# A change to a kernel

A Trainium2 kernel in raw Bass. Each change is traced through the code before it is run; then its result is given, and at the end why.

## The inputs

From the reference program:

~~~python
D_MODEL = 1024
BATCH = 1
SEQ = 1024
DEPTH = 2
DEC_BATCH = 8
DEC_SEQ = 1
PAST_LEN = 1024
PAGE_SIZE = 128
GROUP_W = D_MODEL // 4
EPS = 1e-6
NEG_BIG = -1e30
LRU_W = GROUP_W
LRU_BLOCKS = 4
LRU_BD = LRU_W // LRU_BLOCKS
CONV_W = 4
LRU_C = 8.0
ATT_HEADS = 4
ATT_KV_HEADS = 2
ATT_GROUPS = ATT_HEADS // ATT_KV_HEADS
HEAD_DIM = GROUP_W // ATT_HEADS
ROT_DIM = HEAD_DIM // 4
ROPE_THETA = 500000.0
WINDOW = 128
HG_HEADS = 4
HG_DK = GROUP_W // HG_HEADS
HG_DV = GROUP_W // HG_HEADS
ML_HEADS = 4
ML_D = GROUP_W // ML_HEADS
CHUNK = 64
D_FF = 4 * D_MODEL
PLE_DIM = 256
IN_SIZES = (LRU_W, LRU_W,
            ATT_HEADS * HEAD_DIM, ATT_KV_HEADS * HEAD_DIM, ATT_KV_HEADS * HEAD_DIM,
            GROUP_W, GROUP_W, GROUP_W, GROUP_W,
            GROUP_W, GROUP_W, GROUP_W, GROUP_W, ML_HEADS, ML_HEADS)
D_IN = sum(IN_SIZES)
SPLIT_IDX = tuple(int(v) for v in np.cumsum(IN_SIZES)[:-1])
kernel_name = 'hybrid_rglru_swa_hgrn2_mlstm_step'
F32 = jnp.float32
~~~

The reference program's inputs, by name, type and shape:

~~~text
x_prompt: float32 [1, 1024, 1024]
x_sample: float32 [8, 1, 1024]
p_prompt: float32 [2, 1, 1024, 256]
p_sample: float32 [2, 8, 1, 256]
state_rglru_h: float32 [2, 8, 256]
state_rglru_conv: float32 [2, 8, 3, 256]
cache_swa_k: float32 [2, 8, 128, 2, 64]
cache_swa_v: float32 [2, 8, 128, 2, 64]
state_hgrn_s: float32 [2, 8, 4, 64, 64]
state_mlstm_c: float32 [2, 8, 4, 64, 64]
state_mlstm_n: float32 [2, 8, 4, 64]
state_mlstm_m: float32 [2, 8, 4]
norm1_g: float32 [2, 1024]
w_in: float32 [2, 1024, 3080]
conv_w: float32 [2, 4, 256]
conv_b: float32 [2, 256]
lru_wr: float32 [2, 4, 64, 64]
lru_br: float32 [2, 256]
lru_wi: float32 [2, 4, 64, 64]
lru_bi: float32 [2, 256]
lru_lam: float32 [2, 256]
q_norm_g: float32 [2, 64]
k_norm_g: float32 [2, 64]
attn_sinks: float32 [2, 4]
hgrn_gamma: float32 [2, 256]
hgrn_norm_g: float32 [2, 64]
mlstm_ib: float32 [2, 4]
mlstm_fb: float32 [2, 4]
mlstm_norm_g: float32 [2, 64]
w_out: float32 [2, 1024, 1024]
norm2_g: float32 [2, 1024]
w_up: float32 [2, 1024, 4096]
w_down: float32 [2, 4096, 1024]
w_ple_gate: float32 [2, 1024, 1024]
w_ple_proj: float32 [2, 256, 1024]
~~~

## The kernel

This version passes the check below. Parts that the changes do not touch are left out, as marked.

~~~python
from contextlib import ExitStack
import numpy as np
import concourse.bass as bass
from concourse import mybir
ALU = mybir.AluOpType
ACT = mybir.ActivationFunctionType
AX_X = mybir.AxisListType.X
F32 = mybir.dt.float32
F32R = mybir.dt.float32r
U32 = mybir.dt.uint32
P = 128
LAYERS, SEQ, DEC, D, D_FF, PLE = 2, 1024, 8, 1024, 4096, 256
T = SEQ + DEC
TT = T // 3
KT = D // P
CH = 128
NC = SEQ // CH
NLEV = 7
NEG = -1e30
# ... lines 20 to 26 stand in the diff
            dq0=10, dq1=11, cq0=0, cq1=1, cf0=2, cf1=3, cg0=6, cg1=7, dk0=16, dk1=17, do0=18, do1=19)
VT_COL = dict(bv=0, ci0=128, ci1=256, dv0=384, dv1=512)
N_WIN, N_OUT, N_FF, N_PLE = len(WIN), KT, FF_STEPS * 8, KT + 2
# ... lines 30 to 32 left out
C_ID, C_ONE, C_BLK, C_ROT, C_MD, C_MP, C_MC, C_EYE, C_LEV = 0, 128, 256, 384, 512, 640, 768, 896, 960
C_SEL = C_LEV + NLEV * 64
N_CONST = C_SEL + 2 * P
_sizes = dict(g1=8, g2=8, cw=8, cb=2, br=2, bi=2, lam=2, qg=1, kg=1, hg=1, mg=1, gam=4, lm=1, sink=4,
              sinkc=1, ib=1, fb=1, wr=256, wi=256, conv=48, h0=16, n0=16, m0=8)
# ... lines 38 to 41 left out
_sizes = dict(convp=6, convs=48, hp=2, hs=16, np=2, ns=16, mp=1, ms=8)
OC, N_SO = {}, 0
for _n, _s in _sizes.items():
    OC[_n] = N_SO
# ... lines 46 to 52 stand in the diff
        o += [('attn', c)] + fill[c]
    o += [('sattn', 0), ('job', 15), ('sattn', 1), ('job', 16), ('sattn', 2), ('job', 17), ('job', 18), ('hprep', 0),
          ('job', 19), ('hsample', 0), ('job', 20), ('job', 21), ('hsample', 1), ('job', 22), ('hdiag', 0)]
    fill = {1: [('job', 23)], 3: [('job', 24)], 4: [('mprep', 0)], 5: [('mprep', 1)],
# ... lines 57 to 63 left out
def build(nc, x_in, consts, rope_in, par_in, w_in, p_in, kc_in, vc_in, hs_in, cs_in,
          y_out, so_out, kv_out, kc_out, vc_out, hp_out, cp_out, hs_out, cs_out):
    with ExitStack() as ctx:
# ... lines 67 to 70 left out
        def sb(name, shape, dt=F32, stack=ctx):
            return stack.enter_context(nc.sbuf_tensor(name, shape, dt))
        sems = []
        pj = ctx.enter_context(nc.psum_tensor("pj", [P, 3, 512], F32))
        pm = ctx.enter_context(nc.psum_tensor("pm", [P, 5, 512], F32))
        res = sb("res", [P, KT, T])
# ... lines 77 to 79 left out
        small = sb("small", [P, 2 * T])
# ... lines 81 to 84 left out
        nrm, sqr = small[:, 0:T], small[:, T:2 * T]
# ... lines 86 to 89 left out
        with ExitStack() as proj:
            n_hi, n_lo = sb("n_hi", [P, KT, T], F32R, proj), sb("n_lo", [P, KT, T], F32R, proj)
        with ExitStack() as rows_mem:
            mrow = sb("mrow", [P, 2 * KT, T], stack=rows_mem)
        inter, em = mrow[:, 6:8, :], mrow[:, KT + 6:KT + 8, :]
        with ExitStack() as ff:
            hid_hi, hid_lo = (sb(n, [P, FF_TILES, T], F32R, ff) for n in ("hid_hi", "hid_lo"))
        ple_out = sb("ple_out", [P, 2 * FF_TILES, T])
        relu, hsq = sb("relu", [P, 2, T]), sb("hsq", [P, 2, T])
        ple_hi, ple_lo = sb("ple_hi", [P, 2, T], F32R), sb("ple_lo", [P, 2, T], F32R)
        ple_raw, ple_proj, ple_sig = hsq, ple_out[:, 0:4, :], ple_out[:, 4, :]
        with ExitStack() as mixer:
            ext = sb("ext", [P, 12, T], stack=mixer)
            vt = sb("vt", [P, NC, 640], stack=mixer)
        m_hi, m_lo = sb("m_hi", [P, KT, T], F32R), sb("m_lo", [P, KT, T], F32R)
        def slot(a, n=1):
            t = res[:, a:a + n, :] if a < KT else ext[:, a - KT:a - KT + n, :]
            return t if n > 1 else t[:, 0, :]
        def flat(a, n=1):
            return (res[:, a:a + n, :] if a < KT else ext[:, a - KT:a - KT + n, :]).rearrange("p a t -> p (a t)")
        def pc(name, i=0, n=1):
            return par[:, PC[name] + i:PC[name] + i + n]
        def oc(name, i=0, n=1):
            return so[:, OC[name] + i:OC[name] + i + n]
        ident, ones, blk = cst[:, 0:P], cst[:, C_ONE:C_ONE + P], cst[:, C_BLK:C_BLK + P]
        rot, mask_d = cst[:, C_ROT:C_ROT + P], cst[:, C_MD:C_MD + P]
        eye, sel = cst[:, C_EYE:C_EYE + 64], cst[:, C_SEL:C_SEL + 2 * P]
        three = "p (a t) -> p a t"
        pm3 = pm[:, 0:3, 0:TT]
# ... lines 119 to 122 left out
        ev = [sem(f"ev{t}") for t in range(3)]
        cst_ld, par_ld, rope_ld, w_nx = (sem(n) for n in ("cst_ld", "par_ld", "rope_ld", "w_nx"))
        h_ld, ff_l3 = [sem("h_ld0"), sem("h_ld1")], sem("ff_l3")
        smp_ld, st_ld, ple_ld = sem("smp_ld"), sem("st_ld"), sem("ple_ld")
        mix_mm, mix_ev = sem("mix_mm"), sem("mix_ev")
        n1, n2 = ([sem(f"n{i}_" + n) for n in ("sq", "add", "mm", "rs")] for i in (1, 2))
# ... lines 129 to 132 left out
        conv_v, lru_a, lru_v = sem("conv_v"), sem("lru_a"), sem("lru_v")
        rope_a, rope_r, rope_v = sem("rope_a"), sem("rope_r"), sem("rope_v")
# ... lines 135 to 154 left out
        late = ([hi_made, lo_made, par_ld, w_nx, ple_ld, ch_a, ch_v, ch_g, ff_r, ff_q, ff_h, ff_l, ff_l3, ph, pl, pv,
                 r_h, r_l, so_st] + w_ld + mm + ev + n1)
# ... lines 157 to 160 left out
        n0 = [sem("n0_" + n) for n in ("sq", "add", "mm", "rs")]
# ... lines 162 to 172 left out
        early = vt[:, :, 0:CH]
        n_st = early[:, 6:8, :]
        def level(l):
            if l < 4:
                return early[:, 2 * l:2 * l + 2, :]
            return (c_st[:] if l == 4 else pc('wr', (l - 5) * 256, 256).rearrange("p (j t) -> p j t", j=2))
# ... lines 179 to 181 left out
            return v[:, :, :, 0, :], v[:, :, :, 1, :]
        GROUPS = ((0, 1), (2, 3, 4, 5), (6,))
        def sm_half(h):
# ... lines 185 to 190 stand in the diff
        def NORM_LO(k):
            mine = k in DVE_LO
            return (nrm_lo_v if mine else nrm_lo), sum((x in DVE_LO) == mine for x in range(k + 1))
        block = ctx.enter_context(nc.Block())
        @block.sync
        def _(sp):
# ... lines 197 to 206 left out
            with sp.Fori(0, LAYERS) as l:
# ... lines 208 to 211 left out
                sp.dma_start(slot(18, 2), rope_in).then_inc(rope_ld, 16)
# ... lines 213 to 240 left out
        def _(pe):
            def unit(par_j, k0, nk, hi, lo, u, first_waits=None, vals=None, tail=0):
                for ks in ((range(nk),) if not tail else (range(nk - tail), range(nk - tail, nk))):
                    for t in range(3):
                        if ks[0] == 0 and (vals is not None or u):
                            pe.wait_ge(ev[t], u if vals is None else vals)
                        cols = slice(t * TT, (t + 1) * TT)
                        for k in ks:
                            if first_waits is not None and t == 0:
                                first_waits(k)
                            ws = slice((k0 + k) * P, (k0 + k + 1) * P)
                            wh, wl = w_hi[:, par_j, ws], w_lo[:, par_j, ws]
                            pe.matmul(pj[:, t, 0:TT], wh, hi[:, k, cols], start=(k == 0), stop=False)
                            pe.matmul(pj[:, t, 0:TT], wh, lo[:, k, cols], start=False, stop=False)
                            last = pe.matmul(pj[:, t, 0:TT], wl, hi[:, k, cols], start=False, stop=(k == nk - 1))
# ... lines 256 to 266 stand in the diff
                    last = pe.matmul(pm[:, t, 0:TT], ones, nrm[:, t * TT:(t + 1) * TT], start=True, stop=True)
                last.then_inc(sems[2], 1)
            def norm_tile(k):
                pe.wait_ge(*NORM_LO(k))
            def job(j):
# ... lines 272 to 274 left out
            def rows(i):
# ... lines 276 to 281 left out
                    last = pe.matmul(pm[:, 4, c * 8:c * 8 + 4], slot(6)[32:36, c * CH:(c + 1) * CH],
                                     ident[32:36, 32:36], is_transpose=True, start=True, stop=True)
                last.then_inc(rows_t, 1)
# ... lines 285 to 299 stand in the diff
                if v == 0:
                    pe.wait_ge(rows_c, 2)
                if attn_before[v]:
# ... lines 303 to 308 left out
                        last = pe.transpose(pm[:, 4, q * P:(q + 1) * P], src[:, c * CH:(c + 1) * CH], ident)
                    last.then_inc(vt_t, 1)
            def attn(step):
# ... lines 312 to 318 stand in the diff
                    lo_k = 0 if c else CH
                    for j in range(2):
                        for hh in range(2):
                            r = slice(64 * hh, 64 * hh + 64)
# ... lines 323 to 327 left out
                if c >= 0:
# ... lines 329 to 333 left out
                    for j in range(2):
                        for hh in range(2):
                            for h in range(0 if c else 1, 2):
                                last = pe.matmul(pm[64 * hh:64 * hh + 64, 4, j * CH:(j + 1) * CH],
                                                 vt[:, c - 1 + h, 64 * hh:64 * hh + 64], pt[:, 2 * hh + j, h, :],
# ... lines 339 to 352 left out
            for what, i in ORDER:
                if what == 'vt':
# ... lines 355 to 357 left out
            def sattn(part):
# ... lines 359 to 362 left out
                if part == 0:
# ... lines 364 to 374 left out
                elif part == 1:
# ... lines 376 to 386 left out
            def hdiag(_):
                for j in range(2):
                    pe.wait_ge(sm_p, j + 1)
                    for c in range(NC):
                        last = pe.matmul(pm[:, 4, (j * NC + c) * 2:(j * NC + c) * 2 + 2], slot(7)[:, c * CH:(c + 1) * CH],
                                         blk[:, 0:P:64], start=True, stop=True)
                    last.then_inc(sm_t, 1)
            def hchunk(c):
                if c == 0:
# ... lines 396 to 398 left out
                    for t in range(3):
                        pe.wait_ge(ev[t], JOB['cq1'] + 1)
                else:
                    pe.wait_ge(hc_lv, 8 * c)
                for g, levels in enumerate(GROUPS):
# ... lines 404 to 410 left out
                    for l in levels:
# ... lines 412 to 415 left out
                        for j in range(2):
                            if l < 6:
                                out = pm[:, bank + j, :].rearrange("p (h s) -> p h s", h=2)[:, :, at:at + 64]
                                last = pe.matmul(out, el[:, j, :], q_diag[:, l % 4, j], start=True, stop=True)
                                continue
                            for hh in range(2):
                                r = slice(64 * hh, 64 * hh + 64)
# ... lines 423 to 431 left out
                for j in range(2):
                    pe.matmul(pm[:, 2, j * CH:(j + 1) * CH], h_st[:, j, :], qe[:, j, :], start=True, stop=False,
                              skip_group_check=True)
                    for hh in range(2):
                        v0 = 128 + (2 * j + hh) * 64
                        last = pe.matmul(pm[64 * hh:64 * hh + 64, 2, j * CH:(j + 1) * CH], vt[:, c, v0:v0 + 64],
# ... lines 438 to 440 left out
                for j in range(2):
                    last = pe.matmul(pm[:, 3, j * P:(j + 1) * P], ktok[:, j, :], vt[:, c, 128 + j * P:128 + (j + 1) * P],
                                     start=True, stop=True)
                last.then_inc(hc_ot, 1)
            def hsample(part):
                for n in range(2):
                    pe.wait_ge(ss_v, 2 * part + n + 1)
                    pe.matmul(pm[:, 2 * part + n, :], blk, sm_half(1 if part and not n else 0),
                              start=True, stop=True).then_inc(ss_t, 1)
            def gnorm(g, n0):
                for j in range(2):
                    pe.wait_ge(nm_a, 2 * g + j + 1)
                    mix(n0 + j, blk, slot(2 + j))
            def mprep(n):
                if n == 0:
                    for t in range(3):
                        pe.wait_ge(ev[t], N_WIN)
                rows, at = slot(8), (64 if n < 2 else 32)
                for t in range(3):
                    if n:
                        pe.wait_ge(mp_ev, 3 * (n - 1) + t + 1)
                    pe.matmul(pj[:, t, 0:TT], sel[at:at + 4, n % 2 * P:(n % 2 + 1) * P],
                              rows[at:at + 4, t * TT:(t + 1) * TT], start=True, stop=True).then_inc(mp_mm, 1)
# ... lines 464 to 469 left out
            def mchunk(step):
                q, k = slot(10, 2), slot(16, 2)
                c = step
                if c < NC:
                    cc = slice(c * CH, (c + 1) * CH)
# ... lines 475 to 487 left out
                    for j in range(2):
                        for hh in range(2):
                            r = slice(64 * hh, 64 * hh + 64)
                            last = pe.matmul(pj[:, 1 + hh, j * CH:(j + 1) * CH], k[r, j, cc], q[r, j, cc],
                                             start=True, stop=True)
# ... lines 493 to 499 stand in the diff
                c = step - 1
                if c < 0:
# ... lines 502 to 509 left out
                for n, st in enumerate((c_st, n_st)):
                    for j in range(2):
# ... lines 512 to 514 left out
                        for hh in range(2):
                            v0 = 384 + (2 * j + hh) * 64
                            lhs = ones[:, 0:64] if n else vt[:, c, v0:v0 + 64]
                            last = pe.matmul(pm[64 * hh:64 * hh + 64, b, at:at + CH], lhs, a[:, 2 * hh + j, :],
# ... lines 519 to 521 left out
                for j in range(2):
                    pe.matmul(pm[:, 3, j * P:(j + 1) * P], mc_kt[c % 2][:, j, :],
                              vt[:, c, 384 + j * P:384 + (j + 1) * P], start=True, stop=True)
# ... lines 525 to 529 left out
            def msample(piece):
                pe.wait_ge(ss_v, 6 + piece)
                if piece == 4:
                    for j in range(2):
                        last = pe.matmul(pm[:, 4, 384 + j * 8:392 + j * 8], blk, tiny[:, 16 + j * 8:24 + j * 8],
                                         start=True, stop=True)
                else:
                    last = pe.matmul(pm[:, 4, :], blk, sm_half(piece // 2), start=True, stop=True)
                last.then_inc(ss_t, 1)
            steps = dict(job=job, rows=rows, conv=lambda _: None, gate=gate, lru=lambda _: None, rope=rope,
                         vt=vtrans, attn=attn, sattn=sattn, hprep=lambda _: None, hdiag=hdiag, hchunk=hchunk, hsample=hsample,
                         hnorm=lambda _: None, mprep=mprep, mchunk=mchunk, msample=lambda _: None,
                         mnorm=lambda _: gnorm(1, 13))
            def ff_step(i, first=False):
                U0 = N_WIN + N_OUT
                for q in range(4):
                    pe.wait_ge(lo_made, i * 8 + (U0 + q + 1))
                    unit((U0 + q) % 2, 0, KT, m_hi, m_lo, 0,
# ... lines 548 to 554 stand in the diff
                    for m in range(2):
                        unit((U0 + q) % 2, 4 * m, 4, hid_hi, hid_lo, 0,
                             (lambda k: pe.wait_ge(ff_l, i * 3 + (k + 1)) if k < 3 else
# ... lines 558 to 561 left out
            norm(n0)
            pe.wait_ge(n0[3], 2)
            with pe.Fori(0, LAYERS) as l:
                for what, i in ORDER:
                    steps[what](i)
# ... lines 567 to 591 left out
        def _(act):
# ... lines 593 to 599 left out
            def take(dst, func, n, rows=slice(0, P), out_rows=None, **kw):
                for t in range(3):
                    act.wait_ge(mm[t], n)
                    o = dst[out_rows or rows, t * TT:(t + 1) * TT]
                    act.activation(o, pj[rows, t, 0:TT], func, **kw).then_inc(ev[t], 1)
            def lam():
                link(act.activation(tiny[:, 0:2], pc('lam', 0, 2), ACT.Abs))
                act.activation(tiny[:, 2:4], tiny[:, 0:2], ACT.Exp, scale=-1.0).then_inc(lam_a, 1)
                act.wait_ge(lam_v, 1)
                act.activation(tiny[:, 16:20], tiny[:, 12:16], ACT.Exp).then_inc(lam_a, 1)
                act.wait_ge(lam_v, 2)
                act.activation(tiny[:, 6:8], tiny[:, 4:6], ACT.Ln).then_inc(lam_a, 1)
            def square(sems, k):
                if k >= 2:
                    act.wait_ge(sems[1], k - 1)
                act.activation(sqr if k else nrm, res[:, k, :], ACT.Square).then_inc(sems[0], 1)
            def factor(sems):
                act.wait_ge(sems[2], 1)
                act.activation(nrm.rearrange(three, a=3), pm3, ACT.Ln, bias=EPS, scale=1.0 / D).then_inc(sems[3], 1)
                act.wait_ge(sems[3], 1)
                act.activation(nrm, nrm, ACT.Exp, scale=-0.5).then_inc(sems[3], 1)
            def operand(n):
                act.wait_ge(ev[2], N_WIN + n + 1)
                act.activation(m_hi[:, n, :], res[:, n, :], ACT.Identity, scale=pc('g2', n)).then_inc(m_h, 1)
                square(n2, n)
            kind = dict(cq0=ACT.Silu, cq1=ACT.Silu, cg0=ACT.Silu, cg1=ACT.Silu, cf0=ACT.Sigmoid, cf1=ACT.Sigmoid,
                        do0=ACT.Sigmoid, do1=ACT.Sigmoid)
            def job(j):
                name = WIN[j]
                split_hi(j + 1, j if j >= 1 else None)
                if name == 'gates':
                    for t in range(3):
                        act.wait_ge(mm[t], 1)
                        act.activation(slot(8)[0:4, t * TT:(t + 1) * TT], pj[0:4, t, 0:TT], ACT.Copy)
                        act.activation(slot(9)[0:4, t * TT:(t + 1) * TT], pj[32:36, t, 0:TT],
                                       ACT.Copy).then_inc(ev[t], 1)
                    return
                if name in ('ci0', 'ci1'):
                    act.wait_ge(rope_v, 6)
                if name in ('dv0', 'dv1', 'dq0', 'dq1'):
                    act.wait_ge(lru_v, 2)
                    act.wait_ge(rope_v, 6)
# ... lines 642 to 653 left out
                kw = dict(scale=0.125) if name in ('dk0', 'dk1') else {}
                take(slot(SLOT[name]), kind.get(name, ACT.Copy), j + 1, **kw)
                if name in ('ci0', 'ci1', 'dv0', 'dv1'):
                    act.wait_ge(ev[2], j + 1)
                    i = ('ci0', 'ci1', 'dv0', 'dv1').index(name)
                    act.activation(v_smp[:, i, :], slot(SLOT[name])[:, S0:T], ACT.Copy).then_inc(hp_a, 1)
            def rows(i):
                z = slot(9)[0:4, :]
                if i == 0:
                    act.wait_ge(rows_v, 1)
                    link(act.activation(slot(2)[0:4, :], z, ACT.Abs))
                    act.activation(slot(2)[0:4, :], slot(2)[0:4, :], ACT.Exp, scale=-1.0).then_inc(rows_a, 1)
                elif i == 1:
                    act.wait_ge(rows_v, 2)
                    act.activation(slot(5)[0:4, :], slot(3)[0:4, :], ACT.Ln).then_inc(rows_a, 1)
                elif i == 2:
                    act.wait_ge(rows_v, 5)
                    act.activation(slot(6)[32:36, 0:SEQ], slot(2)[0:4, 0:SEQ], ACT.Exp).then_inc(rows_a, 1)
                    act.activation(slot(8)[64:68, :], slot(9)[0:4, :], ACT.Exp).then_inc(rows_a, 1)
                    act.activation(slot(8)[32:36, :], slot(5)[0:4, :], ACT.Exp, scale=-1.0).then_inc(rows_a, 1)
                    act.activation(slot(8)[0:4, S0:T], slot(8)[0:4, S0:T], ACT.Exp).then_inc(rows_a, 1)
                else:
                    act.wait_ge(rows_t, 1)
                    act.activation(bw[:, :, 0, :], pm[:, 3, 0:64].rearrange("p (c e) -> p c e", c=NC)[:, :, 0:4],
# ... lines 678 to 689 stand in the diff
                act.wait_ge(lru_a, 2)
                for j in range(2):
# ... lines 692 to 713 stand in the diff
                                   pm[:, 4, :].rearrange("p (c d) -> p c d", c=4), ACT.Copy).then_inc(vt_c, 1)
            def attn(step):
                c = step
                if c == 0:
                    act.wait_ge(rope_v, 6)
                    act.dma_start(kv_out[l][:, 0, :], slot(16)[:, SEQ - CH:SEQ]).then_inc(kv_st, 16)
                    act.wait_ge(ev[2], JOB['bv'] + 1)
                    act.dma_start(kv_out[l][:, 1, :], slot(17)[:, SEQ - CH:SEQ]).then_inc(kv_st, 16)
                    act.wait_ge(lru_v, 2)
# ... lines 723 to 726 left out
                if c < NC:
# ... lines 728 to 730 left out
                    for i in range(4):
                        act.activation(sc[:, i, lo_k:], sc[:, i, lo_k:], ACT.Exp, bias=tiny[:, b + i:b + i + 1],
                                       accum_out=tiny[:, b + 4 + i:b + 5 + i])
                    act.activation(tiny[:, b + 8:b + 12], tiny[:, b + 8:b + 12], ACT.Exp).then_inc(at_e, 1)
# ... lines 735 to 750 left out
            def sattn(part):
                vc = flat(7)[:, 0:1024].rearrange("p (b d) -> p b d", b=DEC)
                if part == 0:
# ... lines 754 to 757 left out
                    act.activation(flat(2)[0:4, 0:1024], flat(2)[0:4, 0:1024], ACT.Exp).then_inc(sa_a, 1)
                    act.activation(tiny[0:4, 8:16], tiny[0:4, 8:16], ACT.Exp).then_inc(sa_a, 1)
                elif part == 2:
# ... lines 761 to 764 left out
            def hprep(_):
                act.wait_ge(hp_v, 1)
                for j in range(2):
                    act.activation(slot(2 + j), slot(2 + j), ACT.Ln).then_inc(hp_a, 1)
            def hdiag(_):
# ... lines 770 to 772 left out
            def hexp(c):
                for g in range(3):
                    act.wait_ge(hc_sub, 3 * c + g + 1)
                    act.wait_ge(hc_subk, 3 * c + g + 1)
                    if g == 0:
                        last = act.activation(early[:, 0:4, :], early[:, 0:4, :], ACT.Exp)
                    elif g == 1:
                        act.activation(early[:, 4:8, :], early[:, 4:8, :], ACT.Exp)
                        act.activation(level(4), level(4), ACT.Exp)
                        last = act.activation(level(5), level(5), ACT.Exp)
                    else:
                        act.activation(level(6), level(6), ACT.Exp)
                        last = act.activation(ex2[:], ex2[:], ACT.Exp)
# ... lines 786 to 796 left out
            def hsample(part):
                if part == 0:
# ... lines 799 to 801 left out
                    act.activation(tiny[:, 0:16].rearrange("p (j b) -> p j b", j=2), slot(2, 2)[:, :, S0:T],
                                   ACT.Exp).then_inc(ss_a, 1)
# ... lines 804 to 809 left out
            def squares(g, o):
                act.wait_ge(ss_v, 5 if g == 0 else 11)
                act.wait_ge(hc_oc, NC)
                for j in range(2):
# ... lines 814 to 823 stand in the diff
                if part == 0:
                    act.wait_ge(hc_sv, NC)
                    act.dma_start(hp_out[l], h_st[:]).then_inc(mix_st, 16)
                    squares(0, 0)
            def mprep(n):
                if n == 0:
                    act.wait_ge(mm[2], N_WIN)
                for t in range(3):
                    act.wait_ge(mp_mm, 3 * n + t + 1)
                    act.activation((inter if n < 2 else em)[:, n % 2, t * TT:(t + 1) * TT], pj[:, t, 0:TT],
# ... lines 834 to 837 left out
            def mchunk(step):
                w = ex2[:].rearrange("p a j t -> p (a j) t")
                c = step
                if c < NC:
# ... lines 842 to 844 left out
                    for i in range(4):
                        head = 2 * (i % 2) + i // 2
                        last = act.activation(w[:, i, :], pj[:, 0, i * CH:(i + 1) * CH], ACT.Exp,
                                              bias=bw[:, c, 0, head:head + 1])
# ... lines 849 to 863 left out
            def msample(_):
# ... lines 865 to 867 left out
                act.wait_ge(mc_sv, NC)
                act.dma_start(cp_out[l], c_st[:]).then_inc(mix_st, 16)
# ... lines 870 to 876 stand in the diff
                U0 = N_WIN + N_OUT
                for q in range(8):
# ... lines 879 to 885 left out
                    if q < 4:
                        for t in range(3):
                            act.wait_ge(ev[t], i * 12 + (U0 + q + 1))
                        if q >= 2:
                            act.wait_ge(ff_l, i * 3 + (q - 1))
                        act.activation(hid_hi[:, q, :], relu[:, q % 2, :], ACT.Square)
                        act.activation(hsq[:, q % 2, :], relu[:, q % 2, :], ACT.Square).then_inc(ff_h, 1)
# ... lines 893 to 904 left out
            def residual(n):
                act.wait_ge(ev[2], N_WIN + N_OUT + 12 * FF_STEPS - KT + n + 1)
                act.activation(m_hi[:, n, :], res[:, n, :], ACT.Copy).then_inc(r_h, 1)
            for k in range(KT):
                if k % 2 == 0:
                    act.wait_ge(x_ld[k // 2], 16)
                square(n0, k)
            factor(n0)
            act.wait_ge(cst_ld, 64)
            l_now = [None]
            with act.Fori(0, LAYERS) as l:
# ... lines 916 to 922 left out
                for what, i in ORDER:
                    steps[what](i)
# ... lines 925 to 973 left out
        def _(pool):
# ... lines 975 to 1032 left out
            with pool.Fori(0, LAYERS) as l:
# ... lines 1034 to 1039 left out
                for what, c in ORDER:
# ... lines 1041 to 1044 left out
                    if what == 'hdiag':
                        pool.wait_ge(ss_v, 5)
                        for t in range(3):
                            pool.wait_ge(ev[t], JOB['cq1'] + 1)
# ... lines 1049 to 1080 left out
        def _(dve):
            link = linker(dve, ch_v)
            def tt(o, a, b, op):
                return dve.tensor_tensor(o, a, b, op)
# ... lines 1085 to 1110 left out
            def add_squares(sems, k):
                if k:
# ... lines 1113 to 1115 left out
                    tt(nrm, nrm, sqr, ALU.add).then_inc(sems[1], 1)
            def rows(i):
# ... lines 1118 to 1121 left out
                for t in range(3):
                    dve.wait_ge(ev[t], 1)
                dve.wait_ge(y_st, (l_now[0] + 1) * (16 * KT))
                link(dve.memset(so[:], 0.0))
                link(dve.tensor_scalar(ig, ig, pc('ib')[0:4], None, ALU.add))
                dve.tensor_scalar(z, z, pc('fb')[0:4], None, ALU.add).then_inc(rows_v, 1)
# ... lines 1128 to 1143 left out
                link(tt(f[:, SEQ:T], z[:, SEQ:T], pc('m0', 0, 8)[0:4], ALU.add))
                link(tt(m[:, SEQ:T], f[:, SEQ:T], ig[:, SEQ:T], ALU.max))
                link(dve.tensor_copy(oc('mp')[0:4], m[:, SEQ - 1:SEQ]))
                link(dve.tensor_copy(oc('ms', 0, 8)[0:4], m[:, SEQ:T]))
                beta = slot(6)[0:4, :]
                link(tt(beta[:, 0:SEQ], ig[:, 0:SEQ], f[:, 0:SEQ], ALU.subtract))
                link(tt(ig[:, SEQ:T], ig[:, SEQ:T], m[:, SEQ:T], ALU.subtract))
                link(tt(ig[:, 0:SEQ], f[:, 0:SEQ], m[:, 0:SEQ], ALU.subtract))
                link(tt(z[:, SEQ:T], f[:, SEQ:T], m[:, SEQ:T], ALU.subtract))
# ... lines 1153 to 1165 left out
            def conv(_):
                for t in range(3):
                    dve.wait_ge(ev[t], 3)
                cv = pc('conv', 0, 48).rearrange("p (j w b) -> p j w b", j=2, w=3)
                for j in range(2):
                    x, o = slot(10 + j), slot(j)
                    link(dve.tensor_scalar(o, x, pc('cw', 3 * 2 + j), pc('cb', j), ALU.mult, ALU.add))
                    for w in range(3):
                        s = 3 - w
                        wc = pc('cw', w * 2 + j)
                        link(dve.scalar_tensor_tensor(o[:, s:SEQ], x[:, 0:SEQ - s], wc, o[:, s:SEQ], ALU.mult, ALU.add))
                        link(dve.scalar_tensor_tensor(o[:, S0:T], cv[:, j, w, :], wc, o[:, S0:T], ALU.mult, ALU.add))
                    link(dve.tensor_copy(oc('convp', 3 * j, 3), x[:, SEQ - 3:SEQ]))
                    cs = oc('convs', 24 * j, 24).rearrange("p (w b) -> p w b", w=3)
                    link(dve.tensor_copy(cs[:, 0:2, :], cv[:, j, 1:3, :]))
# ... lines 1181 to 1187 stand in the diff
                for j in range(2):
                    dve.wait_ge(lru_a, 5 + j)
                    link(dve.scalar_tensor_tensor(slot(6 + j), slot(2 + j), 1.0, slot(6 + j), ALU.add, ALU.mult))
                for j in range(2):
                    last = tt(slot(4 + j), slot(4 + j), slot(6 + j), ALU.mult)
                link(last)
                for j in range(2):
                    xc, i, a = slot(j), slot(4 + j), slot(2 + j)
                    dve.tensor_tensor_scan(xc[:, 0:SEQ], a[:, 0:SEQ], i[:, 0:SEQ], 0.0, ALU.mult, ALU.add)
                    link(tt(xc[:, S0:T], a[:, S0:T], pc('h0', 8 * j, 8), ALU.mult))
                    link(tt(xc[:, S0:T], xc[:, S0:T], i[:, S0:T], ALU.add))
                    dve.tensor_copy(oc('hp', j), xc[:, SEQ - 1:SEQ])
                    dve.tensor_copy(oc('hs', 8 * j, 8), xc[:, S0:T])
# ... lines 1201 to 1221 stand in the diff
                    sc = flat(c % 2)[:, 0:1024].rearrange("p (i s) -> p i s", i=4)
                    lo_k, b = (0 if c else CH), 12 * (c % 2)
# ... lines 1224 to 1230 left out
                if c < NC:
# ... lines 1232 to 1241 left out
                    link(tt(mx, mx, pc('sink', 0, 4), ALU.max))
                    link(tt(tiny[:, b + 8:b + 12], pc('sink', 0, 4), mx, ALU.subtract))
                    dve.tensor_scalar(tiny[:, b:b + 4], mx, -1.0, None, ALU.mult).then_inc(at_m, 1)
                    dve.wait_ge(at_m, c + 1)
            def sattn(part):
                if part:
# ... lines 1248 to 1253 left out
                for j in range(2):
                    link(dve.tensor_copy(qb[0:64, :, j], slot(14 + j)[0:64, S0:T]))
                    link(dve.tensor_copy(qb[64:P, :, 2 + j], slot(14 + j)[64:P, S0:T]))
                kc = flat(6)[:, 0:1024].rearrange("p (b s) -> p b s", b=DEC)
                dve.tensor_copy(kc[:, :, 0], slot(16)[:, S0:T]).then_inc(sa_v, 1)
# ... lines 1259 to 1264 left out
                link(dve.tensor_scalar(mx, mx, pc('sinkc')[0:4], None, ALU.max))
                link(tt(s3, s3, mx.unsqueeze(2).to_broadcast([4, DEC, CH]), ALU.subtract))
                link(dve.tensor_scalar(tiny[0:4, 8:16], mx, -1.0, pc('sinkc')[0:4], ALU.mult, ALU.add))
# ... lines 1268 to 1277 left out
                for j in range(2):
                    link(dve.tensor_copy(slot(14 + j)[0:64, S0:T], o[0:64, :, j]))
                    link(dve.tensor_copy(slot(14 + j)[64:P, S0:T], o[64:P, :, 2 + j]))
                dve.sem_inc(sa_v, 1)
            def hprep(_):
                for t in range(3):
                    dve.wait_ge(ev[t], JOB['cf1'] + 1)
# ... lines 1285 to 1313 left out
            def hchunk(c):
                q = slot(0, 2)[:, :, c * CH:(c + 1) * CH]
                if c == 0:
                    for t in range(3):
                        dve.wait_ge(ev[t], JOB['cq1'] + 1)
# ... lines 1319 to 1402 left out
            def hsample(part):
# ... lines 1404 to 1416 left out
                else:
                    for t in range(3):
                        dve.wait_ge(ev[t], JOB['cq1'] + 1)
# ... lines 1420 to 1424 left out
            def gnorm(g, o, gain, gate0):
                for t in range(3):
                    dve.wait_ge(ev[t], (JOB['cg1'] if g == 0 else JOB['do1']) + 1)
# ... lines 1428 to 1511 left out
            steps = dict(job=lambda _: None, rows=rows, conv=conv, gate=lambda _: None, lru=lru, rope=rope,
                         vt=lambda _: None, attn=attn, sattn=sattn, hprep=hprep, hdiag=lambda _: None, hchunk=hchunk, hsample=hsample,
                         hnorm=lambda part: gnorm(0, 0, 'hg', 6) if part else None, mprep=lambda _: None,
                         mchunk=mchunk, msample=msample, mnorm=lambda _: gnorm(1, 10, 'mg', 18))
            def ff_step(i):
                U0 = N_WIN + N_OUT
                for q in range(4):
                    if q >= 2:
                        dve.wait_ge(ff_h, i * 4 + (q - 1))
                    for t in range(3):
                        cols = slice(t * TT, (t + 1) * TT)
                        dve.wait_ge(mm[t], i * 12 + (U0 + q + 1))
                        dve.scalar_tensor_tensor(relu[:, q % 2, cols], pj[:, t, 0:TT], 0.0, nrm[:, cols],
                                                 ALU.max, ALU.mult).then_inc(ev[t], 1)
                dve.wait_ge(ff_h, i * 4 + 4)
                tt(hid_lo[:, 3, :], hsq[:, 1, :], hid_hi[:, 3, :].bitcast(F32), ALU.subtract).then_inc(ff_l3, 1)
                for n in range(KT):
                    for t in range(3):
                        cols = slice(t * TT, (t + 1) * TT)
                        dve.wait_ge(mm[t], i * 12 + (U0 + 4 + n + 1))
                        tt(res[:, n, cols], res[:, n, cols], pj[:, t, 0:TT], ALU.add).then_inc(ev[t], 1)
# ... lines 1533 to 1535 left out
            dve.wait_ge(n0[3], 2)
            l_now = [None]
            with dve.Fori(0, LAYERS) as l:
# ... lines 1539 to 1551 left out
                for n in range(N_OUT):
                    dve.wait_ge(h_ld[0 if n < 2 else 1], 16)
                    for t in range(3):
                        cols = slice(t * TT, (t + 1) * TT)
                        dve.wait_ge(mm[t], N_WIN + n + 1)
                        tt(res[:, n, cols], res[:, n, cols], pj[:, t, 0:TT], ALU.add).then_inc(ev[t], 1)
# ... lines 1558 to 1565 left out
                for half in range(2):
                    u += 4
                    for m in range(4):
                        u += 1
                        for t in range(3):
                            dve.wait_ge(ev[t], u)
# ... lines 1572 to 1580 left out
def _weights(w_in, w_out, w_up, w_down, w_gate, w_proj):
# ... lines 1582 to 1586 left out
    for l in range(LAYERS):
# ... lines 1588 to 1600 left out
        rows = np.arange(D)
# ... lines 1602 to 1701 left out
def _results(r):
# ... lines 1703 to 1705 left out
    def part(name, *shape):
# ... lines 1707 to 1742 left out
~~~

## The check

Each version is built for the chip and then run in the instruction-level simulator with its race detector on. The run must end, and the outputs must be finite and agree with the reference within bounds. A version can fail by a data race, a semaphore race, a deadlock, NaN or inf, wrong values, a read of memory that it has not written, or a refusal by the build. The simulator fills memory that was never written with NaN and refuses most reads of bytes that still belong to an earlier tile.

## Change 1, to the kernel above

~~~diff
--- before.py
+++ after.py
@@ -20,7 +20,7 @@
 EPS = 1e-6
 FF_TILES = 4
 FF_STEPS = D_FF // (P * FF_TILES)
-WIN = ['gates', 'ax0', 'ax1', 'ag0', 'ag1', 'q0', 'q1', 'k', 'bv', 'ci0', 'ci1', 'dv0', 'dv1',
+WIN = ['gates', 'ax0', 'ax1', 'q0', 'q1', 'k', 'ag0', 'ag1', 'bv', 'ci0', 'ci1', 'dv0', 'dv1',
        'dq0', 'dq1', 'do0', 'do1', 'cf0', 'cf1', 'cq0', 'cq1', 'dk0', 'cg0', 'cg1', 'dk1']
 JOB = {name: j for j, name in enumerate(WIN)}
 SLOT = dict(ax0=10, ax1=11, ag0=12, ag1=13, q0=14, q1=15, k=16, bv=17, ci0=18, ci1=19, dv0=4, dv1=5,
@@ -46,7 +46,8 @@
     N_SO += _s
 def _order():
     o = [('job', 0), ('rows', 0), ('job', 1), ('rows', 1), ('job', 2), ('job', 3), ('rows', 2), ('job', 4), ('rows', 3),
-         ('conv', 0), ('job', 5), ('job', 6), ('gate', 0), ('lru', 0), ('job', 7), ('job', 8), ('rope', 0), ('vt', 0)]
+         ('conv', 0), ('job', 5), ('rope', 0), ('job', 6), ('rope', 1), ('gate', 0), ('job', 7), ('lru', 0), ('job', 8),
+         ('vt', 0)]
     fill = [[('job', 9)], [('vt', 1)], [('job', 10)], [('vt', 2), ('job', 11)], [], [('vt', 3), ('job', 12)],
             [('job', 13)], [('vt', 4)], [('job', 14)], []]
     for c in range(NC + 2):
@@ -185,6 +186,9 @@
             return flat(7)[:, 512 * h:512 * h + 512]
         def sm_state(j):
             return flat(6)[:, 512 * j:512 * j + 512]
+        vt_flat = vt[:].rearrange("p c d -> p (c d)")
+        rp_sq = [vt_flat[:, n * T:(n + 1) * T] for n in range(3)]
+        rp_rs = [vt_flat[:, 3 * T:4 * T], nrm, sqr]
         mc_att = (att[:], pc('wr', 0, 512).rearrange("p (i t) -> p i t", i=4))
         mc_qe, mc_kt = (qe[:], early[:, 2:4, :]), (ktok[:], early[:, 4:6, :])
         DVE_LO = (2, 5, 7)
@@ -256,11 +260,10 @@
                         if ks[-1] == nk - 1:
                             last.then_inc(mm[t], 1)
             def mix(n, lhs, rhs):
-                if n > 1:
-                    pe.wait_ge(mix_ev, n - 1)
                 for t in range(3):
-                    last = pe.matmul(pm[:, t, 0:TT], lhs, rhs[:, t * TT:(t + 1) * TT], start=True, stop=True)
-                last.then_inc(mix_mm, 1)
+                    if n > 1:
+                        pe.wait_ge(mix_ev, 3 * (n - 2) + t + 1)
+                    pe.matmul(pm[:, t, 0:TT], lhs, rhs[:, t * TT:(t + 1) * TT], start=True, stop=True).then_inc(mix_mm, 1)
             def norm(sems):
                 pe.wait_ge(sems[1], KT - 1)
                 for t in range(3):
@@ -285,15 +288,15 @@
             def gate(_):
                 pe.wait_ge(conv_v, 1)
                 for n, (w, j) in enumerate((('wr', 0), ('wr', 1), ('wi', 0), ('wi', 1))):
-                    mix_first = n + 1
-                    mix(mix_first, pc(w, j * P, P), slot(j))
-            def rope(_):
+                    mix(7 + n, pc(w, j * P, P), slot(j))
+            def rope(part):
                 for n in range(3):
-                    pe.wait_ge(rope_a, n + 1)
-                    mix(5 + n, blk, slot(n))
-                for n in range(3):
-                    pe.wait_ge(rope_v, n + 1)
-                    mix(8 + n, rot, slot(14 + n))
+                    if part == 0:
+                        pe.wait_ge(rope_a, n + 1)
+                        mix(1 + n, blk, rp_sq[n])
+                    else:
+                        pe.wait_ge(rope_v, n + 1)
+                        mix(4 + n, rot, slot(14 + n))
             def vtrans(v):
                 src = slot(SLOT[list(VT_COL)[v]])
                 pe.wait_ge(ev[2], JOB[list(VT_COL)[v]] + 1)
@@ -312,7 +315,7 @@
                 c = step
                 if c < NC:
                     if c == 0:
-                        pe.wait_ge(mix_ev, 10)
+                        pe.wait_ge(mix_ev, 30)
                         pe.wait_ge(rope_v, 6)
                     else:
                         pe.wait_ge(at_m, c)
@@ -493,7 +496,7 @@
                     last.then_inc(mc_t, 1)
                     if c == 0:
                         gnorm(0, 11)
-                        pe.wait_ge(mix_ev, 12)
+                        pe.wait_ge(mix_ev, 36)
                     for j in range(2):
                         last = pe.transpose(pm[:, 2, j * P:(j + 1) * P], k[:, j, cc], ident)
                     last.then_inc(mc_tt, 1)
@@ -548,7 +551,7 @@
                          (lambda k: pe.wait_ge(m_l, k + 1)) if first and q == 0 else None,
                          tail=1 if first and q == 0 else 0, vals=i * 12 + (U0 + q))
                     if first and q == 0:
-                        pe.wait_ge(mix_ev, 14)
+                        pe.wait_ge(mix_ev, 42)
                         norm(n2)
                 for q in range(4, 8):
                     pe.wait_ge(lo_made, i * 8 + (U0 + q + 1))
@@ -678,12 +681,14 @@
                                    ACT.Copy).then_inc(rows_c, 1)
                     act.activation(bw[:, :, 1, :], pm[:, 4, 0:64].rearrange("p (c e) -> p c e", c=NC)[:, :, 0:4],
                                    ACT.Copy).then_inc(rows_c, 1)
+            def take_mix(n, dst, func, **kw):
+                for t in range(3):
+                    act.wait_ge(mix_mm, 3 * (n - 1) + t + 1)
+                    act.activation(dst[:, t * TT:(t + 1) * TT], pm[:, t, 0:TT], func, **kw).then_inc(mix_ev, 1)
             def gate(_):
                 for n in range(4):
-                    act.wait_ge(mix_mm, n + 1)
-                    b = pc('br' if n < 2 else 'bi', n % 2)
-                    act.activation(slot(2 + n).rearrange(three, a=3), pm3, ACT.Sigmoid, bias=b).then_inc(mix_ev, 1)
-                act.wait_ge(mix_ev, 4)
+                    take_mix(7 + n, slot(2 + n), ACT.Sigmoid, bias=pc('br' if n < 2 else 'bi', n % 2))
+                act.wait_ge(mix_ev, 30)
                 act.wait_ge(lam_v, 3)
                 for j in range(2):
                     act.activation(slot(6 + j), slot(2 + j), ACT.Tanh, scale=tiny[:, 10 + j:11 + j]).then_inc(lru_a, 1)
@@ -692,22 +697,25 @@
                     act.activation(slot(2 + j), slot(2 + j), ACT.Exp, scale=tiny[:, 44 + j:45 + j]).then_inc(lru_a, 1)
                 for j in range(2):
                     act.activation(slot(6 + j), slot(6 + j), ACT.Sqrt).then_inc(lru_a, 1)
-                act.wait_ge(ev[2], 5)
+            def lru(_):
+                act.wait_ge(ev[2], JOB['ag1'] + 1)
                 for j in range(2):
                     act.activation(slot(12 + j), slot(12 + j), ACT.Gelu_apprx_tanh).then_inc(lru_a, 1)
-            def rope(_):
-                act.wait_ge(lru_v, 2)
+            def rope(part):
+                if part:
+                    return
                 act.wait_ge(ev[2], JOB['k'] + 1)
                 for n in range(3):
-                    act.activation(slot(n), slot(14 + n), ACT.Square).then_inc(rope_a, 1)
+                    act.activation(rp_sq[n], slot(14 + n), ACT.Square).then_inc(rope_a, 1)
                 for n in range(3):
-                    act.wait_ge(mix_mm, 5 + n)
-                    act.activation(slot(3 + n).rearrange(three, a=3), pm3, ACT.Ln, bias=EPS,
-                                   scale=1.0 / 64).then_inc(mix_ev, 1)
-                    act.wait_ge(mix_ev, 5 + n)
-                    act.activation(slot(3 + n), slot(3 + n), ACT.Exp, scale=-0.5).then_inc(rope_r, 1)
+                    take_mix(1 + n, rp_rs[n], ACT.Ln, bias=EPS, scale=1.0 / 64)
+                act.wait_ge(mix_ev, 9)
+                for n in range(3):
+                    act.activation(rp_rs[n], rp_rs[n], ACT.Exp, scale=-0.5).then_inc(rope_r, 1)
             def vtrans(v):
                 col = VT_COL[list(VT_COL)[v]]
+                if v == 0:
+                    act.wait_ge(rope_v, 6)
                 for h in range(2):
                     act.wait_ge(vt_t, 2 * v + h + 1)
                     act.activation(vt[:, 4 * h:4 * h + 4, col:col + P],
@@ -814,10 +822,8 @@
                     act.activation(slot(2 + j), slot(o + j), ACT.Square).then_inc(nm_a, 1)
             def gnorm(g, n0):
                 for j in range(2):
-                    act.wait_ge(mix_mm, n0 + j)
-                    act.activation(slot(4 + j).rearrange(three, a=3), pm3, ACT.Ln, bias=EPS,
-                                   scale=1.0 / 64).then_inc(mix_ev, 1)
-                act.wait_ge(mix_ev, n0 + 1)
+                    take_mix(n0 + j, slot(4 + j), ACT.Ln, bias=EPS, scale=1.0 / 64)
+                act.wait_ge(mix_ev, 3 * (n0 + 1))
                 for j in range(2):
                     act.activation(slot(4 + j), slot(4 + j), ACT.Exp, scale=-0.5).then_inc(nm_r, 1)
             def hnorm(part):
@@ -870,7 +876,7 @@
             def mnorm(_):
                 squares(1, 10)
                 gnorm(1, 13)
-            steps = dict(job=job, rows=rows, conv=lambda _: None, gate=gate, lru=lambda _: None, rope=rope,
+            steps = dict(job=job, rows=rows, conv=lambda _: None, gate=gate, lru=lru, rope=rope,
                          vt=vtrans, attn=attn, sattn=sattn, hprep=hprep, hdiag=hdiag, hchunk=hchunk, hsample=hsample,
                          hnorm=hnorm, mprep=mprep, mchunk=mchunk, msample=msample, mnorm=mnorm)
             def ff_step(i, first=False, last=False):
@@ -1181,7 +1187,7 @@
                     link(dve.tensor_copy(cs[:, 2, :], x[:, S0:T]))
                 dve.sem_inc(conv_v, 1)
             def lru(_):
-                dve.wait_ge(mix_ev, 4)
+                dve.wait_ge(mix_ev, 30)
                 dve.wait_ge(conv_v, 1)
                 for j in range(2):
                     tt(slot(4 + j), slot(4 + j), slot(j), ALU.mult)
@@ -1201,21 +1207,22 @@
                     dve.wait_ge(lru_a, 7 + j)
                     tt(slot(12 + j), slot(12 + j), xc, ALU.mult).then_inc(lru_v, 1)
                 dve.wait_ge(lru_v, 2)
-            def rope(_):
-                dve.wait_ge(rope_ld, 16)
+            def rope(part):
                 for n in range(3):
-                    dve.wait_ge(rope_r, n + 1)
-                    dve.scalar_tensor_tensor(slot(14 + n), slot(14 + n), pc('kg' if n == 2 else 'qg'), slot(3 + n),
-                                             ALU.mult, ALU.mult).then_inc(rope_v, 1)
-                for n in range(3):
-                    dve.wait_ge(mix_mm, 8 + n)
+                    if part == 0:
+                        dve.wait_ge(rope_r, n + 1)
+                        dve.scalar_tensor_tensor(slot(14 + n), slot(14 + n), pc('kg' if n == 2 else 'qg'), rp_rs[n],
+                                                 ALU.mult, ALU.mult).then_inc(rope_v, 1)
+                        continue
+                    dve.wait_ge(rope_ld, 16)
                     dve.wait_ge(rope_v, 3 + n)
-                    tmp = slot(n)
-                    tt(tmp.rearrange(three, a=3), pm3, slot(19).rearrange(three, a=3), ALU.mult).then_inc(mix_ev, 1)
+                    for t in range(3):
+                        cols = slice(t * TT, (t + 1) * TT)
+                        dve.wait_ge(mix_mm, 3 * (3 + n) + t + 1)
+                        tt(rp_sq[n][:, cols], pm[:, t, 0:TT], slot(19)[:, cols], ALU.mult).then_inc(mix_ev, 1)
                     link(tt(slot(14 + n), slot(14 + n), slot(18), ALU.mult))
-                    dve.wait_ge(mix_ev, 8 + n)
-                    tt(slot(14 + n), slot(14 + n), tmp, ALU.add).then_inc(rope_v, 1)
-                dve.wait_ge(rope_v, 6)
+                    dve.wait_ge(mix_ev, 3 * (4 + n))
+                    tt(slot(14 + n), slot(14 + n), rp_sq[n], ALU.add).then_inc(rope_v, 1)
             def attn(step):
                 c = step - 1
                 if 0 <= c < NC:
~~~

### Trace

1. The hunks, in order.
- `WIN` moves q0, q1, k to jobs 3, 4, 5 and ag0, ag1 to 6, 7.
- `_order` puts rope 0 after job 5, rope 1 after job 6, then gate, job 7, lru, job 8, vt 0.
- `rp_sq` (three T-wide views of `vt`) and `rp_rs` (a fourth `vt` view, `nrm`, `sqr`) are new.
- PE `mix` waits and increments per third, on pm banks 0, 1, 2.
- PE gate uses mixes 7..10; rope uses 1..3 and 4..6.
- PE waits become 30 (attn), 36 (mchunk) and 42 (ff).
- ACT gains `take_mix`, reworks gate, lru and rope, and vtrans waits `rope_v` 6.
- ACT gnorm uses `take_mix`; the ACT steps table now has lru.
- DVE lru waits 30; DVE rope is in two parts, with `mix_ev` raised per third.

2. Job indices. With the new `WIN`, gates=0, ax0=1, ax1=2, q0=3, q1=4, k=5, ag0=6, ag1=7, bv=8. ACT rope waits `ev[2]` at `JOB['k'] + 1` = 6, after job 5. ACT lru waits `JOB['ag1'] + 1` = 8, after job 7. DVE conv waits for 3, and ax0 and ax1 still complete at 3. These agree. Lines 642 to 653 of ACT's job are left out, so any index in them cannot be checked.

3. Space and ownership of the new views. `vt` holds 8·640 = 5120 floats per partition; four views need 4·1032 = 4128, so they fit. Is anything live in `vt` there? The first printed writer of `vt` columns is vtrans 0, whose ACT copy now waits `rope_v` 6, reached after the last DVE add that reads `rp_sq[2]`. `m_lo` of the former layer may share these bytes, but its PE reads precede the new layer's units, and ACT's squares wait on `ev[2]` of job 5. `nrm` and `sqr` serve the norm before job 0; the operands of every job derive from that norm, so job 5 being done covers `nrm`. The definitions around `small` are partly left out. Each `rp_sq` view is written by ACT Square before PE reads it, and each `rp_rs` by Ln before Exp.

4. Totals. Each mix gives 3 `mix_mm` and 3 `mix_ev`. Mixes 1..10 end at 30, gnorm 11 and 12 at 36, gnorm 13 and 14 at 42. The constants 30, 36 and 42 match. In ACT gnorm, `3 * (n0 + 1)` is 36 for n0 = 11 and 42 for 13. Totals close.

5. First trips: mix 1 has no wait, and its matmuls raise `mix_mm` to 1, 2, 3. ACT `take_mix(1)` waits for 1, 2, 3 and raises `mix_ev` to 1, 2, 3. Mix 2 on bank t waits `mix_ev` at t+1, just when mix 1's bank t has been read. All these increments are by ACT, in its order. This holds for mixes 1 to 3.

6. Handover from ACT to DVE, mix 3 to mix 4. Can a DVE increment stand in for an ACT one? PE rope 1 first does `pe.wait_ge(rope_v, n + 1)` with n = 0. `rope_v` 1 needs `rope_r` 1, and ACT issues that Exp only after `act.wait_ge(mix_ev, 9)`. So all nine ACT increments have landed before mix 4 begins, and DVE's first is the tenth. Closed by that chain.

7. Handover from DVE to ACT, mix 6 to mix 7. DVE rope 1 with n = 2 waits `mix_mm` 16, 17, 18 and raises `mix_ev` to 16, 17, 18 by its three reads of pm banks 0, 1, 2. PE's gate waits `conv_v` 1, long met since DVE conv precedes rope, then calls `mix(7, ...)`. Bank 0 waits `mix_ev >= 16`, met by DVE's first third. PE writes bank 0 and raises `mix_mm` to 19. ACT is already in gate: its rope part 1 is `return`, and `take_mix(7)` has only `act.wait_ge(mix_mm, 19)`. ACT reads bank 0 and increments `mix_ev`.

8. Does anything order ACT's increment after DVE's second and third? `mix_mm` 19 proves PE's mix 7 bank 0 matmul complete, and, of `mix_ev`, only that it reached 16. DVE's reads of banks 1 and 2 follow on its own queue and signal nobody else. PE's gate has no `rope_v` wait, and neither has ACT's gate before `take_mix`. ACT's earlier job 6 comes before gate in program order; PE does its job 6 before rope 1, so no third of mix 6 can gate its units.

9. The result in numbers. `mix_ev` is 16; ACT's first increment can make it 17 while DVE's bank 1 read is pending. PE's wait for mix 7 bank 1 is `3 * 5 + 2` = 17, meant for DVE's bank 1 read. It can be met by ACT. PE then overwrites bank 1 under DVE's read. Usual timing probably hides this: DVE's next read needs no new signal, while the other path goes through a matmul and an activation. The missing order remains. The Trainium skill's overview says engines run in parallel and synchronize only through semaphores, and here the semaphore does not tell the two writers apart.

10. The old scheme, for comparison, had one increment per mix, so mix n+1 could not begin before the whole of mix n had been read and the two engines' increments were always in sequence. Splitting into thirds removes that, and the new order puts gate right behind rope 1 with DVE as the last reader.

11. Handover to later mixes. Mixes 7 to 14 are all evacuated by ACT in order. `mix_ev` 30 needs all thirty increments, so DVE lru's wait and ACT's wait at 30 are exact. PE attn waits 30 and `rope_v` 6.

12. Other removed waits. DVE lost its `rope_v` 6 wait at the end of rope. Its next printed use of slots 14 to 16 is in or after attention, whose PE work waits `rope_v` 6, so the chain through PE covers it. ACT's rope lost `lru_v` 2, which guarded slots 0 to 5; rope no longer touches those. Slots 2 to 5 are written by gate after `conv_v`, which DVE raises after its rows work. Operands are legal: fp32 PSUM reads by ACT and DVE, and one PSUM input in the DVE multiply.

13. Weighing. Values, totals and space seem right, and the simulated run may well give good numbers. The fault met first is the unordered pair of increments on `mix_ev` at 17 and 18, present in each layer; the PSUM bank 1 overlap is only its consequence if timing goes badly. The forecast is a semaphore race reported at the mix 6 to mix 7 handover.

Verdict before the run: it fails with a semaphore race (chance of passing: 14 in 100).

### Result

The version failed with a semaphore race.

~~~text
SemaphoreRace: Activation (I-6580) increments semaphore 121:mix_ev from 18 to 19 and is not ordered after PE (I-1307)'s wait for it >= 17, which can be met by DVE (I-8432) (incremented it to 17) and also by this update: on hardware the wait may pass after either.
~~~

## Trying a fix

Steps 8 and 9 found this. PE (I-1307) waits for 17 before bank 1 of mix 7; DVE (I-8432) supplies it, while Activation (I-6580) brings 19, unordered. PE's gate must collect all eighteen counts before mix 7, because mix 7 is what releases ACT.

~~~diff
--- before.py
+++ after.py
@@ -288,4 +288,5 @@
             def gate(_):
                 pe.wait_ge(conv_v, 1)
+                pe.wait_ge(mix_ev, 18)
                 for n, (w, j) in enumerate((('wr', 0), ('wr', 1), ('wi', 0), ('wi', 1))):
                     mix(7 + n, pc(w, j * P, P), slot(j))
~~~

ACT's nineteenth increment needs mix_mm 19, which PE now raises only after mix_ev 18. It is therefore ordered after every DVE increment that the waits for 16, 17 and 18 count, DVE's own included. No deadlock arises: DVE reaches 18 from mix 6 alone. Counts and space stay as they were. The remaining risk is a second fault in left-out users of small or vt, or in ACT's left-out job lines. Chance of passing: 80 in 100.

The patched version passed the check.

The run confirms that `pe.wait_ge(mix_ev, 18)` removes the race and that no other fault stops this version in the simulator; the patched version was not run on a chip. It cures the fault. It gives up some overlap: mix 7's bank 0 can no longer be written while DVE reads banks 1 and 2 of mix 6, nor its bank 1 while DVE reads bank 2. The printed handover at 9 needs no such mend. The "must" in the fix's reasoning is too strong: by the printed code, `act.wait_ge(mix_ev, 18)` in ACT's gate ahead of `take_mix(7, ...)` would also order ACT's increment after all eighteen, and would keep that overlap.

## Why change 1 failed

An increment that a wait for at least a count did not count is safe if it is ordered after that wait or after the increments the wait counted; that rule is settled from the checking tool's source. Before the change, `gate` used mixes 1 to 4, ahead of `rope`. The next mix that ACT emptied after DVE's last was mix 11, behind `pe.wait_ge(mix_ev, 10)`.

A chip could be harmed. If ACT supplied the missing count, PE could write bank 1 before or while DVE reads it. The Trainium skill's PSUM page says the chip does not arbitrate and that colliding reads mostly return wrong data. For that, DVE's bank 1 read would have to be still unfinished when mix 7's bank 0 matmul and ACT's activation on it have completed; this was not run on a chip.

The trace in hindsight. The forecast was right. Steps 7 to 9 decided it. Step 8 is loose where it says DVE's later reads "signal nobody else": each carries `.then_inc(mix_ev, 1)`, and PE waits for those very values, 17 and 18; what is missing is a signal that orders ACT's first gate increment after them. The totals 30, 36 and 42 recount correctly, as does the handover at 9 in step 6. Step 3 guesses that `m_lo` may share bytes with `vt`, and it admits that part of `small` is left out. The patched version, with one added line, supports its space, ownership and total checks in the simulator.

To carry over. When one completion per buffer is split into one per bank on a shared semaphore, check each place where the incrementing engine changes: for each wait that counts the old engine's increments but does not count the new engine's first, that first increment must be ordered after that wait or after the increments it counts. Being ordered after the one that released the first bank is not enough for the waits on the later banks.
